# A change to a kernel

A Trainium2 kernel in Tile. Each change is traced through the code before it is run; then its result is given, and at the end why.

## The inputs

From the reference program:

~~~python
D_MODEL = 1024
BATCH = 1
SEQ = 256
DEPTH = 2
GRID_W = 64
CTX_LEN = 256
HEAD_DIM = 64
ROPE_THETA = 10000.0
A_HEADS = 8
A_KV_HEADS = 2
Q_BLOCK = 128
NA_HEADS = 8
NA_WIN_R = 8
NA_WIN_C = 16
ML_HEADS = 4
ML_HEAD_DIM = 128
ML_CHUNK = 64
N_BRANCH = 3
BRANCH_W = 512
N_GROUPS = 4
EXPERTS_PER_GROUP = 8
N_EXPERTS = N_GROUPS * EXPERTS_PER_GROUP
TOP_K = 2
D_EXPERT = 256
EPS = 1e-6
NEG_INF = -1e30
IN_SPLITS = (
    A_HEADS * HEAD_DIM, A_KV_HEADS * HEAD_DIM, A_KV_HEADS * HEAD_DIM,
    NA_HEADS * HEAD_DIM, NA_HEADS * HEAD_DIM, NA_HEADS * HEAD_DIM,
    ML_HEADS * ML_HEAD_DIM, ML_HEADS * ML_HEAD_DIM, ML_HEADS * ML_HEAD_DIM, ML_HEADS * ML_HEAD_DIM,
    2 * 2 * ML_HEADS,
    N_BRANCH * D_MODEL,
)
IN_WIDTH = sum(IN_SPLITS)
kernel_name = 'hybrid_gqa_natten_mlstm_hmoe_dit'
_drawn_inputs = setup_inputs
def setup_inputs(seed: int = 0) -> dict:
    key = jax.random.key(seed)
    ks = jax.random.split(key, 24)
    f32 = jnp.float32
    nrm = lambda k, shape, s: jax.random.normal(k, shape, f32) * s
    b_ml_i = nrm(ks[11], (DEPTH, 2, ML_HEADS), 0.1)
    b_ml_f = 3.0 + 3.0 * jax.random.uniform(ks[12], (DEPTH, 2, ML_HEADS), f32)
    return {
        'x': nrm(ks[0], (BATCH, SEQ, D_MODEL), 1.0),
        'c': nrm(ks[1], (BATCH, D_MODEL), 1.0),
        'ctx': nrm(ks[2], (BATCH, CTX_LEN, D_MODEL), 1.0),
        'c_ctx': nrm(ks[3], (D_MODEL,), 1.0),
        'w_mod': nrm(ks[4], (DEPTH, D_MODEL, 6 * D_MODEL), 0.5 * D_MODEL ** -0.5),
        'b_mod': nrm(ks[5], (DEPTH, 6 * D_MODEL), 0.02),
        'g_norm': 1.0 + nrm(ks[6], (DEPTH, 2, D_MODEL), 0.02),
        'w_in': nrm(ks[7], (DEPTH, D_MODEL, IN_WIDTH), D_MODEL ** -0.5),
        'b_merge': nrm(ks[8], (DEPTH, N_BRANCH, D_MODEL), 0.02),
        'g_qk': 1.0 + nrm(ks[9], (DEPTH, 4, HEAD_DIM), 0.02),
        'rpb': nrm(ks[10], (DEPTH, NA_HEADS, 2 * NA_WIN_R - 1, 2 * NA_WIN_C - 1), 0.1),
        'b_mlstm': jnp.stack([b_ml_i, b_ml_f], axis=2),
        'g_ml': 1.0 + nrm(ks[13], (DEPTH, ML_HEADS * ML_HEAD_DIM), 0.02),
        'w_branch': nrm(ks[14], (DEPTH, N_BRANCH, BRANCH_W, D_MODEL), BRANCH_W ** -0.5),
        'w_out': nrm(ks[15], (DEPTH, D_MODEL, D_MODEL), D_MODEL ** -0.5),
        'w_group': nrm(ks[16], (DEPTH, D_MODEL, N_GROUPS), D_MODEL ** -0.5),
        'b_group': nrm(ks[17], (DEPTH, N_GROUPS), 0.01),
        'w_router': nrm(ks[18], (DEPTH, D_MODEL, N_EXPERTS), D_MODEL ** -0.5),
        'b_router': nrm(ks[19], (DEPTH, N_EXPERTS), 0.01),
        'w_gate_up': nrm(ks[20], (DEPTH, N_EXPERTS, D_MODEL, 2 * D_EXPERT), D_MODEL ** -0.5),
        'w_down': nrm(ks[21], (DEPTH, N_EXPERTS, D_EXPERT, D_MODEL), D_EXPERT ** -0.5),
    }
def setup_inputs(seed=0):
    import zlib
    import numpy as np
    out = dict(_drawn_inputs(seed))
    spreads = {}
    factors = {'g_norm': 3.071,
     'b_merge': 8.0,
     'g_qk': 8.0,
     'rpb': 8.0,
     'g_ml': 8.0,
     'b_group': 8.0,
     'b_router': 7.69}
    for name, (base, spread) in spreads.items():
        noise = np.random.default_rng([zlib.crc32(name.encode()), seed]).standard_normal(out[name].shape)
        drawn = base * np.exp(spread * noise) if base else spread * noise
        out[name] = jnp.asarray(drawn.astype(out[name].dtype))
    for name, factor in factors.items():
        out[name] = (out[name] * factor).astype(out[name].dtype)
    return out
~~~

## The kernel

This version passes the check below. Parts that the changes do not touch are left out, as marked.

~~~python
from contextlib import ExitStack
import numpy as np
import concourse.bass as bass
import concourse.tile as tile
from concourse import mybir
from concourse._compat import with_exitstack
from concourse.masks import make_identity
F32 = mybir.dt.float32
F32R = mybir.dt.float32r
BF16 = mybir.dt.bfloat16
I32 = mybir.dt.int32
AF = mybir.ActivationFunctionType
ALU = mybir.AluOpType
AX = mybir.AxisListType
PSUM = bass.MemoryType.PSUM
DEPTH = 2
D = 1024
LAT = 256
CTX = 256
N = LAT + CTX
KT = D // 128
EPS = 1e-6
# ... lines 23 to 29 stand in the diff
    def __init__(self, tiles, per):
        self.tiles, self.per = tiles, per
    def __getitem__(self, k):
        return self.tiles[k // self.per][:, k % self.per]
@with_exitstack
def tile_backbone(ctx: ExitStack, tc: tile.TileContext, T, out):
    nc = tc.nc
    const = ctx.enter_context(tc.tile_pool(name="const", bufs=1))
    slab = ctx.enter_context(tc.tile_pool(name="slab", bufs=1))
    wp = ctx.enter_context(tc.tile_pool(name="wp", bufs=1))
    tp = ctx.enter_context(tc.tile_pool(name="tp", bufs=1))
    ps = ctx.enter_context(tc.tile_pool(name="ps", bufs=1, space=PSUM))
    cnt = [0]
# ... lines 43 to 49 stand in the diff
        t = slab.tile([128, 2048], dtype, tag=tag, name=nm(tag), bufs=SB[tag])
        v = t[:, :n]
        if len(shape) == 2:
            v = v.rearrange("p (a b) -> p a b", b=shape[1])
        elif len(shape) == 3:
            v = v.rearrange("p (a b c) -> p a b c", b=shape[1], c=shape[2])
        return v
    def t2(shape, dtype=F32, tag="t2", bufs=4):
        return tp.tile([128] + list(shape), dtype, tag=tag, name=nm(tag), bufs=bufs)
    def bank(tag, bufs):
        return ps.tile([128, 512], F32, tag=tag, name=nm(tag), bufs=bufs)
    def pmm():
        return bank("mm", 4)
    def pat():
        return bank("at", 2)
    def ptr():
        return bank("tr", 1)
    def transposed(dst, src, use=None):
        dst, src = (x if isinstance(x, list) else [x] for x in (dst, src))
# ... lines 69 to 78 left out
    def pao():
        return bank("ao", 1)
    def a2(shape, dtype=F32):
        return t2(shape, dtype, tag="a2", bufs=4)
    stream = ["p"]
    def small(shape, dtype=F32, tag=None, bufs=1):
        n = int(np.prod(shape))
        w = max(n, 8)
        if tag is None:
            if n <= 8:
                tag, bufs, w = "s1" + stream[0], (12 if stream[0] == "p" else 2), 8
            else:
                tag, bufs, w = "sm" + stream[0], (7 if stream[0] == "p" else 4), 32
        t = tp.tile([128, w], dtype, tag=tag, name=nm(tag), bufs=bufs)
        v = t[:, :n]
        if len(shape) == 2:
            v = v.rearrange("p (a b) -> p a b", b=shape[1])
        elif len(shape) == 3:
            v = v.rearrange("p (a b c) -> p a b c", b=shape[1], c=shape[2])
        return v
    ctile = {}
    def cst(name, shape, dtype=F32):
# ... lines 101 to 103 left out
    ident = cst("ident", [128])
# ... lines 105 to 107 left out
    def load(name, shape, src, eng=None):
        t = cst(name, shape)
        (eng or nc.gpsimd).dma_start(t, src)
        return t
# ... lines 112 to 114 left out
    X = [None]
    def load_x(src, tag, nt, eng=nc.scalar):
        X[0] = slabs(tag, nt)
        n = X[0].per
        for i, t in enumerate(X[0].tiles):
            eng.dma_start(t, src[:, n * i:n * i + n, :nt])
    bmerge = load("bmerge", [DEPTH, 3, KT], T["bmerge"])
    gml = load("gml", [DEPTH, 4], T["gml"])
    gqkT = load("gqkT", [DEPTH, 4], T["gqkT"])
    bml = load("bml", [DEPTH, 16], T["bml"].partition_broadcast(128))
    cmask = load("cmask", [64], T["cmask"])
    mmask = cst("mmask", [2, 2, 256], BF16)
    nc.gpsimd.dma_start(mmask, T["mmask"])
    tri = t2([4, 128], tag="t2")
# ... lines 129 to 135 stand in the diff
        out=before, in0=iota8.unsqueeze(1).to_broadcast([128, 8, 8]), in1=iota8.unsqueeze(2).to_broadcast([128, 8, 8]),
        op=ALU.is_lt)
    iota32 = load("iota32", [32], T["iota32"])
    iotap = load("iotap", [1], T["iotap"])
    id32 = cst("id32", [32], F32R)
    nc.vector.tensor_copy(id32, tri[:, 2, 0:32])
    tribs = cst("tribs", [128], BF16)
    nc.vector.tensor_copy(tribs, tri[:, 3])
    onesb = cst("onesb", [128], BF16)
    nc.vector.memset(onesb, 1.0)
    powm = cst("powm", [8])
    nc.vector.memset(powm, -0.5)
    hbm = cst("hbm", [DEPTH, 3, KT])
# ... lines 149 to 153 left out
    th = small([KT, 2])
    nc.scalar.activation(th, cT, AF.Tanh, bias=0.0, scale=0.5)
    c2 = small([KT, 2])
    nc.vector.scalar_tensor_tensor(c2, th, 1.0, cT, op0=ALU.add, op1=ALU.mult)
    nc.vector.tensor_scalar(cpad[:, 0:16].rearrange("p (k v) -> p k v", v=2), c2, 0.5, None, op0=ALU.mult)
    WB = 3
    def wraw(src, shape):
        t = wp.tile([128, 2048], F32, tag="wraw", name=nm("wraw"), bufs=WB)
        v = t[:, :shape[0] * shape[1]].rearrange("p (a b) -> p a b", b=shape[1])
        nc.sync.dma_start(v, src)
        return v
# ... lines 165 to 171 left out
        for src in pieces:
            hi = wp.tile([128, 1024], F32R, tag="whi", name=nm("whi"), bufs=3)
            lo = wp.tile([128, 1024], F32R, tag="wlo", name=nm("wlo"), bufs=3)
# ... lines 175 to 182 left out
    modT = [cst(f"modT{l}", [48, 2]) for l in range(DEPTH)]
# ... lines 184 to 187 left out
        for kk in range(2):
# ... lines 189 to 198 left out
        nc.vector.tensor_reduce(dst, view, axis=AX.X, op=ALU.add)
# ... lines 200 to 204 left out
        for _ in range(n):
            if len(mods) > stop:
                mod_chunk(*mods.pop(0), acc)
    class Stats:
        def __init__(self, nt, split=True):
# ... lines 210 to 224 left out
        def cols(self, p):
# ... lines 226 to 247 left out
    def norm_scale(l, which, ks):
        part = 0 if which == 0 else 3
# ... lines 250 to 256 left out
    def modulate(l, which, k, A, dst, xk, r, nt):
        part = 0 if which == 0 else 3
        xn = a2([512])
        (nc.gpsimd if k % 2 else nc.vector).tensor_tensor(out=xn[:, :nt], in0=xk[:, :nt], in1=r[:, :nt], op=ALU.mult)
        for v_ in range(nt // 256):
# ... lines 262 to 276 left out
    def slabs(tag, nq, dtype=F32):
        per = 2048 // nq
        return Slabs([s8(tag, [per, nq], dtype) for _ in range(KT // per)], per)
    def split_psum(hi, lo, p):
        nc.scalar.copy(hi, p)
        nc.vector.tensor_sub(lo, p, hi.bitcast(F32))
    def prep(src):
        return wsplit(wraw(src, [KT, 256]), [KT, 256])
    def mixers(l, need_ctx, xsrc, stats):
# ... lines 286 to 288 left out
        def scaled(ks, A=None):
# ... lines 290 to 296 left out
        def shifted(ks, A=None):
# ... lines 298 to 328 left out
        if l == 0:
# ... lines 330 to 342 left out
                nc.sync.dma_start(x.tiles[i // 2][:, 2 * (i % 2):2 * (i % 2) + 2], T["xT"][:, 2 * i:2 * i + 2])
            wm = {4: mod_w(4, "h")}
            w0 = wraw(win[12], [KT, 256])
# ... lines 346 to 399 left out
        def proj_t(src, ntt, wid=256):
# ... lines 401 to 417 left out
        def proj_f(src, nt, use, hh=hh, hl=hl):
# ... lines 419 to 461 left out
        def to_T(parts, H, dst, gain, lat_gain):
            for p in range(H // 2):
                q = pmm()
                for t in range(2 * len(parts)):
                    src = parts[t // 2][:, t % 2, 2 * p:2 * p + 2, :].rearrange("p h d -> p (h d)")
# ... lines 467 to 487 left out
        def attention(qT, kTv, vof, bias, yh, yl):
            def part(p, o, lat):
                k0, nkt = (0, 4) if lat else (2, 2)
                q0, nk = 128 * k0, 128 * nkt
                for qt in range(2):
                    PT = tp.tile([128, 2, 4, 128], F32, tag="PT", name=nm("PT"), bufs=PTB)
                    q = slice(q0 + 128 * qt, q0 + 128 * qt + 128)
                    S = [pat()[:, :nk] for _ in range(2)]
# ... lines 496 to 505 left out
                    if lat:
                        P = [a2([512]) for _ in range(2)]
                    else:
                        P = a2([512])
                        P = [P[:, 0:256], P[:, 256:512]]
# ... lines 511 to 542 left out
        def merge(br, yh, yl, G=None):
            for c in range(4):
                wb = wsplit(wraw(T["wbr"][l, br, c], [4, 256]), [4, 256])
                def branch(i, g):
                    f = 2 * c + i
                    bp = pmm()
                    cc = slice(128 * i, 128 * i + 128)
# ... lines 550 to 607 left out
        nc.scalar.activation(ab, ab, AF.Exp, bias=0.0, scale=-1.0)
        nc.scalar.activation(ab, ab, AF.Ln, bias=1.0, scale=1.0)
# ... lines 610 to 642 left out
        def gate_rows(h):
            nG[h] = tp.tile([128, 2, 512], F32, tag="PT", name=nm("nG"), bufs=PTB)
            for d in range(2):
                gp = pao()
# ... lines 647 to 655 left out
        def scan_tiles(h, lat):
# ... lines 657 to 659 left out
            W = s8(("y", "y", "mg")[unit[0] % 3], [2, 2, 512])
# ... lines 661 to 678 left out
            for j in range(2):
                t = tb + j
                S = pat() if lat else Sb[:, 256 * j:256 * j + 256]
# ... lines 682 to 694 left out
            for j in range(2):
                P = W[:, j, 0, :nk]
# ... lines 697 to 780 left out
        def bias(p, qt):
# ... lines 782 to 792 left out
        w0 = []
# ... lines 794 to 799 left out
        xT = X[0]
# ... lines 801 to 808 left out
        for c in range(4):
            wh, wl = wsplit(w0[c], [KT, 256]) if c < len(w0) else prep(T["wout"][l, c])
            for i in range(2):
                f = 2 * c + i
                p = pmm()
                cc = slice(128 * i, 128 * i + 128)
                for k in range(KT):
                    mm3(p[:, :nq], wh[k][:, cc], wl[k][:, cc], mh[k][:, :nq], ml[k][:, :nq], k == 0, k == KT - 1)
                for v_ in range(nq // 256):
                    s = slice(256 * v_, 256 * v_ + 256)
                    nc.vector.scalar_tensor_tensor(
                        xT[f][:, s], p[:, s], modT[l][:, 16 + f, v_:v_ + 1], xT[f][:, s], op0=ALU.mult, op1=ALU.add)
                st.step(xT[f])
                rt.step(xT[f], f)
# ... lines 823 to 867 stand in the diff
            mt = tp.tile([128, 4, 256], F32, tag="PT", name=nm("mt"), bufs=PTB).rearrange("p a b -> p (a b)")
            w = mt[:, 0:288].rearrange("p (k e) -> p k e", e=36)
            nc.gpsimd.dma_start(w, T["wr"][l])
            br = mt[:, 936:972]
            nc.gpsimd.dma_start(br, T["br"][l].partition_broadcast(128))
            self.lg = mt[:, 0:144].rearrange("p (t e) -> p t e", e=36)
            self.A = norm_scale(l, 1, slice(0, KT))
            self.c = mt[:, 864:936].rearrange("p (v e) -> p v e", e=36)
            self.wA = []
            cp = pat()
            for v_ in range(nt // 256):
                wa = mt[:, 288 * (v_ + 1):288 * (v_ + 2)].rearrange("p (k e) -> p k e", e=36)
                nc.vector.tensor_tensor(
                    out=wa, in0=w, in1=self.A[:, :, v_:v_ + 1].to_broadcast([128, KT, 36]), op=ALU.mult)
                self.wA.append(wa)
                for k in range(KT):
                    nc.tensor.matmul(
                        cp[:, 36 * v_:36 * v_ + 36], lhsT=modT[l][:, 24 + k, v_:v_ + 1].to_broadcast([128, 128]),
                        rhs=w[:, k], start=(k == 0), stop=(k == KT - 1))
                nc.vector.tensor_tensor(out=self.c[:, v_], in0=cp[:, 36 * v_:36 * v_ + 36], in1=br, op=ALU.add)
        def step(self, xk, k):
            ntt = self.nt // 128
            for t in range(ntt):
                nc.tensor.matmul(
                    self.ps[:, 36 * t:36 * t + 36], lhsT=xk[:, 128 * t:128 * t + 128], rhs=self.wA[t // 2][:, k],
                    start=(k == 0 and t == 0), stop=(k == KT - 1 and t == ntt - 1))
        def finish(self, st):
            ntt = self.nt // 128
            r = self.r = st.cols(self.ps[:, 256:256 + 2 * ntt])
            lg = self.lg[:, :ntt]
            nc.vector.tensor_tensor(
                out=lg, in0=self.ps[:, :36 * ntt].rearrange("p (t e) -> p t e", e=36),
                in1=r.unsqueeze(2).to_broadcast([128, ntt, 36]), op=ALU.mult)
            for v_ in range(self.nt // 256):
                c = slice(2 * v_, 2 * v_ + 2)
                nc.vector.tensor_tensor(
                    out=lg[:, c], in0=lg[:, c], in1=self.c[:, v_:v_ + 1].to_broadcast([128, 2, 36]), op=ALU.add)
            return self.lg
    def first_max(src, shape, iota_b, red_shape):
        mx = small(red_shape)
        nc.vector.tensor_reduce(mx, src, axis=AX.X, op=ALU.max)
        full = [128] + list(shape)
        eq = small(shape)
        nc.vector.tensor_tensor(out=eq, in0=src, in1=mx.unsqueeze(2).to_broadcast(full), op=ALU.is_equal)
        nc.vector.scalar_tensor_tensor(eq, eq, -64.0, iota_b, op0=ALU.mult, op1=ALU.add)
        ix = small(red_shape)
        nc.vector.tensor_reduce(ix, eq, axis=AX.X, op=ALU.min)
        nc.vector.tensor_tensor(out=eq, in0=eq, in1=ix.unsqueeze(2).to_broadcast(full), op=ALU.is_equal)
        return mx, eq
# ... lines 917 to 928 stand in the diff
        gmx, goh = first_max(lgg, [ntt, 4], iota4, [ntt])
        le = t2([512])[:, :ntt * 32].rearrange("p (t g e) -> p t g e", t=ntt, g=4)
        nc.vector.tensor_tensor(
            out=le, in0=lg[:, :ntt, 4:36].rearrange("p t (g e) -> p t g e", g=4),
            in1=goh.unsqueeze(3).to_broadcast([128, ntt, 4, 8]), op=ALU.mult)
        les = small([ntt, 8])
        nc.vector.tensor_reduce(les, le.rearrange("p t g e -> p t e g"), axis=AX.X, op=ALU.add)
        big = [128, ntt, 8, 8]
        lj, li = les.unsqueeze(2).to_broadcast(big), les.unsqueeze(3).to_broadcast(big)
        ge, gt = (t2([512])[:, :ntt * 64].rearrange("p (t i j) -> p t i j", t=ntt, i=8) for _ in range(2))
        nc.vector.tensor_tensor(out=ge, in0=lj, in1=li, op=ALU.is_ge)
        nc.vector.tensor_tensor(out=gt, in0=lj, in1=li, op=ALU.is_gt)
        nc.vector.tensor_tensor(
            out=ge, in0=ge, in1=before.unsqueeze(1).to_broadcast(big), op=ALU.mult)
        nc.vector.tensor_tensor(out=ge, in0=ge, in1=gt, op=ALU.max)
        place = small([ntt, 8])
        nc.vector.tensor_reduce(place, ge, axis=AX.X, op=ALU.add)
        oh = small([ntt, 8])
        nc.vector.tensor_scalar(oh, place, 2.0, None, op0=ALU.is_lt)
        sel = tp.tile([128, 4, 32], BF16, tag="sel", name=nm("sel"), bufs=1)
        gb = goh.unsqueeze(3).to_broadcast([128, ntt, 4, 8])
        nc.vector.tensor_tensor(
            out=sel[:, :ntt].rearrange("p t (g e) -> p t g e", g=4), in0=gb,
            in1=oh.unsqueeze(2).to_broadcast([128, ntt, 4, 8]), op=ALU.mult)
# ... lines 953 to 961 stand in the diff
        key = rw[:, :ntt, 64:96]
        nc.vector.scalar_tensor_tensor(key, sel[:, :ntt], 1024.0, rkv, op0=ALU.mult, op1=ALU.add)
        ge = small([ntt, 4])
        nc.vector.tensor_tensor(out=ge, in0=lgg, in1=gmx.unsqueeze(2).to_broadcast([128, ntt, 4]), op=ALU.subtract)
        nc.scalar.activation(ge, ge, AF.Exp)
        pg = small([ntt])
        nc.vector.tensor_reduce(pg, ge, axis=AX.X, op=ALU.add)
        m1 = small([ntt])
        nc.vector.tensor_reduce(m1, les, axis=AX.X, op=ALU.max)
        pe = small([ntt, 8])
        nc.vector.tensor_tensor(out=pe, in0=les, in1=m1.unsqueeze(2).to_broadcast([128, ntt, 8]), op=ALU.subtract)
# ... lines 973 to 975 left out
        nc.vector.tensor_reduce(den, pe, axis=AX.X, op=ALU.add)
# ... lines 977 to 990 left out
        rwT = tp.tile([128, 512], F32R, tag="ropet", name=nm("rwT"), bufs=1)
        nc.vector.tensor_copy(rwT[:96, :nt], tq[:96, :nt])
        mx = small([1])
        nc.vector.tensor_reduce(mx, key, axis=AX.XY, op=ALU.max)
# ... lines 995 to 1000 left out
        for i in range(ntt // 2):
            hth.append(s8("h", [2, D], F32R))
            htl.append(s8("h", [2, D], F32R))
        for g in range(4):
            hk = []
            for k in (2 * g, 2 * g + 1):
                hk.append(t2([512]))
                modulate(l, 1, k, rt.A[:, k], hk[-1], xT[k], r, nt)
            for i in range(ntt // 2):
                q = pmm()
                for j in range(2):
                    for n_ in range(2):
                        o = 256 * j + 128 * n_
                        nc.tensor.transpose(
# ... lines 1015 to 1163 stand in the diff
                w = s8("qkv", [KT, 256])
                nc.sync.dma_start(w, T["wmod"][mods[0]])
                mod_chunk(*mods.pop(0), pat, w)
        top = nc.values_load(mi[0:1, 0:1], min_val=0, max_val=2048,
                             skip_runtime_bounds_check_because="the key is 1024 + a rank below 512, or a rank")
        with tc.If(top >= 1024 + CAP):
            over = t2([512])[:, :ntt * 32].rearrange("p (t e) -> p t e", e=32)
            nc.vector.tensor_scalar(over, key, float(1024 + CAP), None, op0=ALU.is_ge)
            nc.vector.tensor_tensor(out=dw[:, :ntt], in0=dw[:, :ntt], in1=over, op=ALU.mult)
            ec = mt[:, 512:544]
            nc.vector.tensor_copy(ec, iota32)
            hT = Slabs([s8("mg", [4, N]) for _ in range(2)], 4)
            for t in range(ntt):
                for k in range(KT):
                    q = ptr()
                    c = slice(128 * k, 128 * k + 128)
# ... lines 1180 to 1224 stand in the diff
                    nxt[0].step(xT[f])
            else:
                for f in range(0, KT, 2):
                    emit(f)
        return nxt[0]
    st, rt = mixers(0, True, T["xT"], None)
    st = moe(0, N, st, rt)
    sp = ctx.enter_context(tc.tile_pool(name="spill", bufs=1, space=bass.MemoryType.DRAM))
    xs = sp.tile([128, KT, N], F32, name="xs")
    for i in range(2):
        nc.scalar.dma_start(xs[:, 4 * i:4 * i + 4], X[0].tiles[i])
    st, rt = mixers(1, False, xs, st)
    moe(1, LAT, st, rt)
def _pack(inputs):
    a = {k: np.asarray(v) for k, v in inputs.items()}
    P = 128
    def kmaj(w):
        return np.ascontiguousarray(w.reshape(w.shape[0] // P, P, w.shape[1]).transpose(1, 0, 2))
    T = {}
# ... lines 1244 to 1263 left out
    aq = np.concatenate([np.arange(64 * h, 64 * h + 64) for h in A_ORDER])
    cols = np.concatenate([
        np.arange(512, 768), aq, np.arange(1280, 2304), np.arange(768, 1280),
        np.arange(3328 + 256, 3840), np.arange(2304, 3328), np.arange(3840, 4352), np.arange(4368, 7440)])
    assert len(cols) == 28 * 256
    T["win"] = np.ascontiguousarray(
        w[:, :, cols].reshape(DEPTH, KT, P, 28, 256).transpose(0, 3, 2, 1, 4))
    pc = np.concatenate([np.arange(3328, 3328 + 256), np.arange(4352, 4368)])
    T["winp"] = np.ascontiguousarray(w[:, :, pc].reshape(DEPTH, KT, P, 272).transpose(0, 2, 1, 3))
    wb = a["w_branch"].copy()
    wb[:, 0] = a["w_branch"][:, 0][:, aq]
    T["wbr"] = np.ascontiguousarray(wb.reshape(DEPTH, 3, 4, P, 4, 256).transpose(0, 1, 4, 3, 2, 5))
    T["wout"] = np.ascontiguousarray(a["w_out"].reshape(DEPTH, KT, P, 4, 256).transpose(0, 3, 2, 1, 4))
    T["wr"] = np.ascontiguousarray(
# ... lines 1278 to 1286 stand in the diff
    C = {}
    t = np.arange(LAT)
    row, col = (t // 64).astype(np.float32), (t % 64).astype(np.float32)
    inv = np.float32(10000.0) ** (-np.arange(16, dtype=np.float32) / np.float32(16))
    ang = np.concatenate([row[:, None] * inv, col[:, None] * inv], axis=-1).astype(np.float32)
    cs = np.stack([np.cos(ang), np.sin(ang)], axis=1).astype(np.float32)
    C["rope"] = np.ascontiguousarray(cs.reshape(2, 128, 2, 32).transpose(1, 0, 2, 3))
    c = np.arange(64)
    st = np.clip(c - 8, 0, 48)
    ok = (c[None] >= st[:, None]) & (c[None] < st[:, None] + 16)
    cm = np.where(ok, 0.0, NEG).astype(np.float32)
    C["cmask"] = np.concatenate([cm, cm], axis=0)
    s = np.arange(256)
    mm = np.zeros((2, 2, 128, 256), np.float32)
    for qt in range(2):
        q = np.arange(128) + 128 * qt
        mm[qt, 0] = np.where(s[None] <= q[:, None], 0.0, -NEG)
        mm[qt, 1] = np.where(s[None] >= q[:, None], 0.0, -NEG)
    C["mmask"] = np.ascontiguousarray(mm.transpose(2, 0, 1, 3)).astype(mybir.dt.np(BF16))
    p = np.arange(128)
# ... lines 1307 to 1322 stand in the diff
    }
    out = nc.dram_tensor("out_x", (128, KT, LAT), F32, kind="ExternalOutput").ap()
    with tile.TileContext(nc, schedule_with_timeline_sim=True) as tc:
        tile_backbone(tc, T, out)
    r = run_bass_kernel_spmd(nc, [{"in_" + n: v for n, v in arrays.items()}], core_ids=[0])
    y = np.asarray(r.results[0]["out_x"])
    return np.ascontiguousarray(y.transpose(2, 1, 0).reshape(1, LAT, D))
~~~

## The check

Each version is built for the chip and then run in the instruction-level simulator with its race detector on. The run must end, and the outputs must be finite and agree with the reference within bounds. A version can fail by a data race, a semaphore race, a deadlock, NaN or inf, wrong values, a read of memory that it has not written, or a refusal by the build. The simulator fills memory that was never written with NaN and refuses most reads of bytes that still belong to an earlier tile. Tile gives a tile its slot at its first write; tiles of one tag take their slots in the order in which the code first writes them, while other ready work may be reordered; a deadlock over slots is found when the kernel is built.

## Change 1, to the kernel above

~~~diff
--- before.py
+++ after.py
@@ -23,7 +23,7 @@
 NEG = -1e30
 E_NUM = 32
 DE = 256
-CAP = 64
+CAP = 32
 PTB = 3
 A_ORDER = (0, 4, 1, 5, 2, 6, 3, 7)
 class Slabs:
@@ -43,7 +43,7 @@
     def nm(p):
         cnt[0] += 1
         return f"{p}_{cnt[0]}"
-    SB = {"h": 4, "mg": 2, "qkv": 6, "y": 2}
+    SB = {"h": 4, "mg": 2, "qkv": 6, "y": 3}
     def s8(tag, shape, dtype=F32):
         n = int(np.prod(shape))
         assert n <= 2048
@@ -129,7 +129,7 @@
     nc.gpsimd.dma_start(tri, T["tri"])
     trib = cst("trib", [2, 128], BF16)
     nc.vector.tensor_copy(trib, tri[:, 0:2])
-    iota64 = load("iota64", [64], T["iota64"])
+    iotas = load("iotas", [CAP], T["iotas"])
     iota8 = load("iota8", [8], T["iota8"])
     before = cst("before", [8, 8])
     nc.vector.tensor_tensor(
@@ -823,45 +823,37 @@
         start_fetch(l, nq)
         return st, rt
     fetched, slot_tags, lead = {}, [], []
-    last_pair = E_NUM // 2 - 1
+    NQ = E_NUM // 4
     def start_fetch(l, nt):
+        fetched.clear()
         if nt == N:
-            slot_tags[:] = ["qkv"] * 4 + ["mg"] * 2 + ["wraw"] * 3
+            slot_tags[:] = ["qkv"] * 4 + ["wraw"] * 3
+            fetch_up(l, 0, range(4))
         else:
             slot_tags[:] = ["qkv"] * 4 + ["mg", "y"] + ["qkv"] + ["h"] * 2 + ["wraw"] * 2 + ["mg", "wraw"] + ["whi", "wlo"] * 3
-        for hf in range(1 if nt == N else 2):
-            fetch_up(l, 0, (hf,))
-            fetch_up(l, 1, (hf,))
-        if nt != N:
+            fetch_up(l, 0)
+            fetch_up(l, 1)
             fetch_down(l, 0)
-    def fetch_slots(k, n):
+    def fetch_slot(src):
         def slot(k):
             tag = slot_tags.pop(0)
             if tag not in ("mg", "y"):
                 slot_tags.append(tag)
             if tag not in ("wraw", "whi", "wlo"):
-                return s8(tag, [k, n])
-            t = wp.tile([128, k * n], F32R if tag != "wraw" else F32, tag=tag, name=nm(tag), bufs=WB)
-            return (t.bitcast(F32) if tag != "wraw" else t).rearrange("p (a b) -> p a b", b=n)
+                return s8(tag, [k, 512])
+            t = wp.tile([128, k * 512], F32R if tag != "wraw" else F32, tag=tag, name=nm(tag), bufs=WB)
+            return (t.bitcast(F32) if tag != "wraw" else t).rearrange("p (a b) -> p a b", b=512)
         h = 2 if slot_tags[0] in ("whi", "wlo") else 1
-        return Slabs([slot(k // h) for _ in range(h)], k // h)
-    def fill(w, src, cols=slice(None)):
+        w = Slabs([slot(4 // h) for _ in range(h)], 4 // h)
         for i, t in enumerate(w.tiles):
-            nc.sync.dma_start(t[:, :, cols], src[:, w.per * i:w.per * i + w.per, cols])
-    def fetch_up(l, pr, hfs=(0, 1)):
-        if pr <= last_pair:
-            gu = fetched.setdefault(("up", pr), [[None, None], [None, None]])
-            for hf in hfs:
-                for e in range(2):
-                    gu[e][hf] = fetch_slots(4, 512)
-                    fill(gu[e][hf], T["wgu"][l, 2 * pr + e, :, 4 * hf:4 * hf + 4])
-    def fetch_down(l, pr):
-        if pr <= last_pair:
-            wd = fetched["down", pr] = [fetch_slots(2, D) for _ in range(2)]
-            halves = [slice(0, 512), slice(512, D)] if pr == last_pair else [slice(None)]
-            for cols in halves:
-                for e in range(2):
-                    fill(wd[e], T["wdn"][l, 2 * pr + e], cols)
+            nc.sync.dma_start(t, src[:, w.per * i:w.per * i + w.per])
+        return w
+    def fetch_up(l, q, ks=range(KT)):
+        if q < NQ:
+            fetched.setdefault(("up", q), []).extend(fetch_slot(T["wgu"][l, q, k]) for k in ks)
+    def fetch_down(l, q):
+        if q < NQ:
+            fetched["down", q] = [[fetch_slot(T["wdn"][l, q, cc, kk]) for kk in range(2)] for cc in range(2)]
     class Router:
         def __init__(self, l, nt):
             self.l, self.nt, self.ps = l, nt, pat()
@@ -917,12 +909,12 @@
     def moe(l, nt, st, rt):
         xT = X[0]
         ntt = nt // 128
-        npair = E_NUM // 2
+        ns = nt // 256
         lg = rt.finish(st)
         if l == 0:
             mod_fill(5)
-            fetch_up(l, 0, (1,))
-            fetch_up(l, 1, (1,))
+            fetch_up(l, 0, range(4, KT))
+            fetch_up(l, 1)
             fetch_down(l, 0)
         iota4 = iota8[:, 0:4].unsqueeze(1).to_broadcast([128, ntt, 4])
         lgg = lg[:, :ntt, 0:4]
@@ -953,9 +945,9 @@
         rk = pat()
         rkv = rk[:, :ntt * 32].rearrange("p (t e) -> p t e", e=32)
         for t in range(ntt):
-            for j in range(t + 1):
+            for j in range(2 * (t // 2), t + 1):
                 nc.tensor.matmul(
-                    rkv[:, t], lhsT=(tribs if j == t else onesb), rhs=sel[:, j], start=(j == 0), stop=(j == t))
+                    rkv[:, t], lhsT=(tribs if j == t else onesb), rhs=sel[:, j], start=(j % 2 == 0), stop=(j == t))
         mt = tp.tile([128, 4, 256], F32, tag="PT", name=nm("mt"), bufs=PTB).rearrange("p a b -> p (a b)")
         rw = mt[:, 0:384].rearrange("p (t e) -> p t e", e=96)
         dw = mt[:, 384:512].rearrange("p (t e) -> p t e", e=32)
@@ -1015,149 +1007,148 @@
                             q[:, o:o + 128], hk[n_][:, 256 * i + 128 * j:256 * i + 128 * j + 128], ident)
                 c = slice(256 * g, 256 * g + 256)
                 split_psum(hth[i][:, :, c], htl[i][:, :, c], q.rearrange("p (j c) -> p j c", j=2))
-        ys = {}
-        Cs = {}
+        ys, Cs, ths = {}, {}, {}
         nxt = [None]
-        def combine(pairs):
-            if l == 0 and pairs[-1] == npair - 1:
+        def combine(q):
+            if l == 0 and q == NQ - 1:
                 nxt[0] = Stats(nt, False)
             for f in range(KT):
                 p = pmm()
-                n_ = 0
-                for pr in pairs:
+                for v_ in range(ns):
+                    c = slice(256 * v_, 256 * v_ + 256)
                     for part in range(2):
                         nc.tensor.matmul(
-                            p[:, :nt], lhsT=ys[pr][:, part, 128 * f:128 * f + 128], rhs=Cs[pr][:, :nt],
-                            start=(n_ == 0), stop=(n_ == 2 * len(pairs) - 1))
-                        n_ += 1
-                for v_ in range(nt // 256):
+                            p[:, c], lhsT=ys[q, v_][:, part, 128 * f:128 * f + 128], rhs=Cs[q][:, c],
+                            start=(part == 0), stop=(part == 1))
+                for v_ in range(ns):
                     c = slice(256 * v_, 256 * v_ + 256)
                     nc.vector.scalar_tensor_tensor(
                         xT[f][:, c], p[:, c], modT[l][:, 40 + f, v_:v_ + 1], xT[f][:, c], op0=ALU.mult, op1=ALU.add)
                 if nxt[0] is not None:
                     nxt[0].step(xT[f])
-                if l == DEPTH - 1 and pairs[-1] == npair - 1 and f % 2 == 1:
+                if l == DEPTH - 1 and q == NQ - 1 and f % 2 == 1:
                     emit(f - 1)
         def emit(f):
             nc.sync.dma_start(out[:, f:f + 2], xT.tiles[0][:, f:f + 2])
-        def one_hots(q):
+        def one_hots(o):
             if nt == N:
                 t_ = wp.tile([128, 1024], F32R, tag="whi", name=nm("whi"), bufs=3)
             else:
                 t_ = tp.tile([128, 1024], F32R, tag="PT", name=nm("S"), bufs=PTB)
-            S = t_[:, :256 * ntt].rearrange("p (t e s) -> p t e s", t=ntt, e=4)
+            S = t_[:, :256 * ntt].rearrange("p (t e s) -> p t e s", t=ntt, e=8)
             for j in range(ntt):
                 nc.vector.tensor_tensor(
-                    out=S[:, j], in0=rw[:, j, 64 + 4 * q:68 + 4 * q].unsqueeze(2).to_broadcast([128, 4, 64]),
-                    in1=iota64.unsqueeze(1).to_broadcast([128, 4, 64]), op=ALU.is_equal)
-            return t_[:, :256 * ntt].rearrange("p (t n) -> p t n", t=ntt)
-        def gather(S, xe, k2):
+                    out=S[:, j], in0=rw[:, j, 64 + 8 * o:72 + 8 * o].unsqueeze(2).to_broadcast([128, 8, CAP]),
+                    in1=iotas.unsqueeze(1).to_broadcast([128, 8, CAP]), op=ALU.is_equal)
+            return t_[:, :256 * ntt].rearrange("p (v t n) -> p v t n", t=2, n=256)
+        def gather(S, v_, xe, k2):
             p = pmm()
             for k in (2 * k2, 2 * k2 + 1):
-                for t in range(ntt):
+                for t in range(2):
                     for part, ht in enumerate((hth, htl)):
                         nc.tensor.matmul(
                             p[:, 256 * (k % 2):256 * (k % 2) + 256],
-                            lhsT=ht[t // 2][:, t % 2, 128 * k:128 * k + 128], rhs=S[:, t],
-                            start=(t == 0 and part == 0), stop=(t == ntt - 1 and part == 1))
+                            lhsT=ht[v_][:, t, 128 * k:128 * k + 128], rhs=S[:, v_, t],
+                            start=(t == 0 and part == 0), stop=(t == 1 and part == 1))
             nc.scalar.copy(xe[:, 2 * k2:2 * k2 + 2], p.rearrange("p (k n) -> p k n", k=2))
         whs = tp.tile([128, 16], F32, tag="whs", name=nm("whs"), bufs=1)
         def scatter_mats(q):
-            sx = t2([4, 64], F32R)
-            nc.vector.tensor_copy(sx[:96], id32[:96, 4 * q:4 * q + 4].unsqueeze(2).to_broadcast([96, 4, 64]))
+            sx = t2([4, CAP], F32R)
+            nc.vector.tensor_copy(sx[:96], id32[:96, 4 * q:4 * q + 4].unsqueeze(2).to_broadcast([96, 4, CAP]))
             sx = sx.rearrange("p e s -> p (e s)")
             if nt == N:
-                ct = wp.tile([128, 1024], F32R, tag="wlo", name=nm("wlo"), bufs=3)
+                C = wp.tile([128, 1024], F32R, tag="wlo", name=nm("wlo"), bufs=3)
             else:
-                ct = t2([512], F32R)
-            for pi in range(2):
-                pr = 2 * q + pi
-                C = ct[:, nt * pi:nt * pi + nt]
-                Cs[pr] = C
-                kb = pao()
-                nc.tensor.matmul(
-                    kb[:, :nt], lhsT=sx[64:96, 128 * pi:128 * pi + 128], rhs=rwT[64:96, :nt], start=True, stop=True)
-                nc.vector.tensor_scalar(C[:, :nt], kb[:, :nt], iotap, None, op0=ALU.is_equal)
-                wbk = pao()
-                nc.tensor.matmul(
-                    wbk[:, :nt], lhsT=sx[0:64, 128 * pi:128 * pi + 128], rhs=rwT[0:64, :nt], start=True, stop=True)
-                junk = t2([512])
+                C = t2([512], F32R)
+            Cs[q] = C
+            kb = pao()
+            nc.tensor.matmul(kb[:, :nt], lhsT=sx[64:96], rhs=rwT[64:96, :nt], start=True, stop=True)
+            nc.vector.tensor_scalar(C[:, :nt], kb[:, :nt], iotap, None, op0=ALU.is_equal)
+            wbk = pao()
+            nc.tensor.matmul(wbk[:, :nt], lhsT=sx[0:64], rhs=rwT[0:64, :nt], start=True, stop=True)
+            junk = t2([512])
+            for v_ in range(ns):
+                c = slice(256 * v_, 256 * v_ + 256)
                 nc.vector.tensor_tensor_reduce(
-                    junk[:, :nt], wbk[:, :nt], C[:, :nt].bitcast(F32), 0.5, 0.0, ALU.mult, ALU.add, whs[:, pr:pr + 1])
-        def gate_up(pr, xe, gp, ks=range(KT)):
-            gu = fetched["up", pr]
+                    junk[:, c], wbk[:, c], C[:, c].bitcast(F32), 0.5, 0.0, ALU.mult, ALU.add,
+                    whs[:, 2 * q + v_:2 * q + v_ + 1])
+        def gate_up(q, xe, gps, ks=range(KT)):
             for k in ks:
-                for e in range(2):
-                    s0 = 128 * (pr % 2) + 64 * e
-                    nc.tensor.matmul(
-                        gp[64 * e:64 * e + 64], lhsT=xe[:, k, s0:s0 + 64], rhs=gu[e][k // 4][k % 4],
-                        start=(k == 0), stop=(k == KT - 1))
-        def swiglu(pr, gp):
+                w = fetched["up", q][k]
+                for v_ in range(ns):
+                    for e in range(4):
+                        s0 = 128 * (q % 2) + CAP * e
+                        nc.tensor.matmul(
+                            gps[v_][CAP * e:CAP * e + CAP], lhsT=xe[v_][:, k, s0:s0 + CAP], rhs=w[e],
+                            start=(k == 0), stop=(k == KT - 1))
+        def swiglu(q, v_, gp):
             th = a2([512])
             nc.scalar.activation(th[:, 0:256], gp[:, 0:256], AF.Tanh, bias=0.0, scale=0.5)
             nc.vector.scalar_tensor_tensor(
                 th[:, 0:256], th[:, 0:256], 1.0, gp[:, 0:256], op0=ALU.add, op1=ALU.mult)
             nc.vector.scalar_tensor_tensor(
-                th[:, 256:512], th[:, 0:256], whs[:, pr:pr + 1], gp[:, 256:512], op0=ALU.mult, op1=ALU.mult)
-            return th
-        def act_T(th):
-            q = ptr()
-            for i in range(2):
-                nc.tensor.transpose(q[:, 128 * i:128 * i + 128], th[:, 256 + 128 * i:384 + 128 * i], ident)
-            aT = t2([2, 256], tag="kva", bufs=2)[:, :, 0:128]
-            nc.scalar.copy(aT, q[:, 0:256].rearrange("p (a b) -> p a b", a=2))
+                th[:, 256:512], th[:, 0:256], whs[:, 2 * q + v_:2 * q + v_ + 1], gp[:, 256:512],
+                op0=ALU.mult, op1=ALU.mult)
+            ths[q, v_] = th
+        def act_T(q):
+            p = ptr()
+            for v_ in range(ns):
+                for i in range(2):
+                    c = 256 * v_ + 128 * i
+                    nc.tensor.transpose(p[:, c:c + 128], ths[q, v_][:, 256 + 128 * i:384 + 128 * i], ident)
+            aT = t2([ns, 2, 128], tag="kva", bufs=2)
+            nc.scalar.copy(aT, p[:, 0:nt].rearrange("p (v a b) -> p v a b", v=ns, a=2))
             return aT
-        def down(pr, aT):
-            wd = fetched.pop(("down", pr))
-            y = s8("mg", [2, D], F32R)
-            ys[pr] = y
+        def down(q, aT):
+            wd = fetched.pop(("down", q))
+            for v_ in range(ns):
+                ys[q, v_] = s8("mg", [2, D], F32R)
             for cc in range(2):
-                yp = pmm()
-                for kk in range(2):
-                    for e in range(2):
-                        nc.tensor.matmul(
-                            yp[64 * e:64 * e + 64], lhsT=aT[:, kk, 64 * e:64 * e + 64],
-                            rhs=wd[e][kk][:, 512 * cc:512 * cc + 512], start=(kk == 0), stop=(kk == 1))
                 c = slice(512 * cc, 512 * cc + 512)
-                split_psum(y[:, 0, c], y[:, 1, c], yp)
-            if pr % 2 == 1:
-                combine([pr - 1, pr])
-        def ahead(pr):
-            fetch_up(l, pr + 2)
-            fetch_down(l, pr + 1)
+                for v_ in range(ns):
+                    yp = pmm()
+                    for kk in range(2):
+                        for e in range(4):
+                            nc.tensor.matmul(
+                                yp[CAP * e:CAP * e + CAP], lhsT=aT[:, v_, kk, CAP * e:CAP * e + CAP],
+                                rhs=wd[cc][kk][e], start=(kk == 0), stop=(kk == 1))
+                    split_psum(ys[q, v_][:, 0, c], ys[q, v_][:, 1, c], yp)
         S = one_hots(0)
-        xe = s8("y", [KT, 256])
+        xe = [s8("y", [KT, 256]) for _ in range(ns)]
         scatter_mats(0)
-        gps = [pat(), pat()]
+        gps = [pat() for _ in range(ns)]
         for hf in range(2):
             for k2 in (2 * hf, 2 * hf + 1):
-                gather(S, xe, k2)
-            for pr in range(2):
-                gate_up(pr, xe, gps[pr], range(4 * hf, 4 * hf + 4))
-        pend = None
-        for q in range(8):
-            if q < 7:
-                S = one_hots(q + 1)
-                xe_next = s8("y", [KT, 256])
+                for v_ in range(ns):
+                    gather(S, v_, xe[v_], k2)
+            gate_up(0, xe, gps, range(4 * hf, 4 * hf + 4))
+        for q in range(NQ):
+            o = q // 2
+            if q % 2 == 0 and o < 3:
+                S = one_hots(o + 1)
+                xe_next = []
             if q > 0:
-                scatter_mats(q)
-            for pi in range(2):
-                pr = 2 * q + pi
-                if pend is not None:
-                    aT = act_T(pend[1])
-                ahead(pr)
-                gp = gps[pi] if q == 0 else pat()
-                if q > 0:
-                    gate_up(pr, xe, gp)
-                th = swiglu(pr, gp)
-                if pend is not None:
-                    down(pend[0], aT)
-                pend = pr, th
-                if q < 7:
-                    gather(S, xe_next, 2 * pi)
-                    gather(S, xe_next, 2 * pi + 1)
-            xe = xe_next
-        down(pend[0], act_T(pend[1]))
+                aT = act_T(q - 1)
+                gps = [pat() for _ in range(ns)]
+                gate_up(q, xe, gps)
+            for v_ in range(ns):
+                swiglu(q, v_, gps[v_])
+            fetch_up(l, q + 2)
+            fetch_down(l, q + 1)
+            if q > 0:
+                down(q - 1, aT)
+                combine(q - 1)
+            if q + 1 < NQ:
+                scatter_mats(q + 1)
+            if o < 3:
+                if ns == 2 or q % 2 == 0:
+                    xe_next.append(s8("y", [KT, 256]))
+                for k2 in range(4) if ns == 2 else (2 * (q % 2), 2 * (q % 2) + 1):
+                    gather(S, len(xe_next) - 1, xe_next[-1], k2)
+                if q % 2 == 1:
+                    xe = xe_next
+        down(NQ - 1, act_T(NQ - 1))
+        combine(NQ - 1)
         if l == 0:
             lead.append((prep(T["win"][1, 12]), norm_scale(1, 0, slice(0, KT))))
             for _ in range(5):
@@ -1180,45 +1171,47 @@
                     nc.tensor.matmul(q[:, :128], lhsT=hth[t // 2][:, t % 2, c].bitcast(F32), rhs=ident, start=True, stop=False)
                     nc.tensor.matmul(q[:, :128], lhsT=htl[t // 2][:, t % 2, c].bitcast(F32), rhs=ident, start=False, stop=True)
                     nc.vector.tensor_copy(hT[k][:, 128 * t:128 * t + 128], q[:, :128])
-            with tc.For_i(0, E_NUM, 1) as e:
-                g0 = wraw(T["wgu"][l, bass.ds(e, 1), :, 0:4].rearrange("o p k n -> (o p) k n"), [4, 512])
-                g1 = wraw(T["wgu"][l, bass.ds(e, 1), :, 4:8].rearrange("o p k n -> (o p) k n"), [4, 512])
-                w0 = wraw(T["wdn"][l, bass.ds(e, 1)].rearrange("o p k n -> (o p) k n"), [2, 1024])
-                wq = small([32])
-                nc.vector.tensor_scalar(wq, ec, 0.0, 0.5, op0=ALU.is_equal, op1=ALU.mult)
-                nc.vector.tensor_scalar(ec, ec, -1.0, None, op0=ALU.add)
-                pickd = t2([512])[:, :ntt * 32].rearrange("p (t e) -> p t e", e=32)
-                nc.vector.tensor_tensor(
-                    out=pickd, in0=dw[:, :ntt], in1=wq.unsqueeze(1).to_broadcast([128, ntt, 32]), op=ALU.mult)
-                wt = small([ntt])
-                nc.vector.tensor_reduce(wt, pickd, axis=AX.X, op=ALU.add)
-                aT = s8("y", [2, 512])
-                for t in range(ntt):
-                    gp = pat()
-                    for k in range(KT):
-                        nc.tensor.matmul(
-                            gp, lhsT=hT[k][:, 128 * t:128 * t + 128], rhs=(g0, g1)[k // 4][:, k % 4],
-                            start=(k == 0), stop=(k == KT - 1))
-                    th = t2([512])
-                    nc.scalar.activation(th[:, 0:256], gp[:, 0:256], AF.Tanh, bias=0.0, scale=0.5)
-                    nc.vector.scalar_tensor_tensor(
-                        th[:, 0:256], th[:, 0:256], 1.0, gp[:, 0:256], op0=ALU.add, op1=ALU.mult)
-                    nc.vector.scalar_tensor_tensor(
-                        th[:, 256:512], th[:, 0:256], wt[:, t:t + 1], gp[:, 256:512], op0=ALU.mult, op1=ALU.mult)
-                    q = ptr()
-                    for i in range(2):
-                        nc.tensor.transpose(q[:, 128 * i:128 * i + 128], th[:, 256 + 128 * i:384 + 128 * i], ident)
-                    nc.scalar.copy(aT[:, :, 128 * t:128 * t + 128], q[:, 0:256].rearrange("p (a b) -> p a b", a=2))
-                for f in range(KT):
-                    p = pmm()
-                    for kk in range(2):
-                        nc.tensor.matmul(
-                            p[:, :nt], lhsT=w0[:, kk, 128 * f:128 * f + 128], rhs=aT[:, kk, :nt],
-                            start=(kk == 0), stop=(kk == 1))
-                    for v_ in range(nt // 256):
-                        c = slice(256 * v_, 256 * v_ + 256)
+            with tc.For_i(0, NQ, 1) as q4:
+                for e in range(4):
+                    g0, g1 = (wraw(
+                        T["wgu"][l, bass.ds(q4, 1), 4 * hf:4 * hf + 4, :, e].rearrange("o k p n -> p (o k) n"), [4, 512])
+                        for hf in range(2))
+                    w0 = wraw(T["wdn"][l, bass.ds(q4, 1), :, :, :, e].rearrange("o c k p n -> p (o c k) n"), [4, 512])
+                    wq = small([32])
+                    nc.vector.tensor_scalar(wq, ec, 0.0, 0.5, op0=ALU.is_equal, op1=ALU.mult)
+                    nc.vector.tensor_scalar(ec, ec, -1.0, None, op0=ALU.add)
+                    pickd = t2([512])[:, :ntt * 32].rearrange("p (t e) -> p t e", e=32)
+                    nc.vector.tensor_tensor(
+                        out=pickd, in0=dw[:, :ntt], in1=wq.unsqueeze(1).to_broadcast([128, ntt, 32]), op=ALU.mult)
+                    wt = small([ntt])
+                    nc.vector.tensor_reduce(wt, pickd, axis=AX.X, op=ALU.add)
+                    aT = s8("y", [2, 512])
+                    for t in range(ntt):
+                        gp = pat()
+                        for k in range(KT):
+                            nc.tensor.matmul(
+                                gp, lhsT=hT[k][:, 128 * t:128 * t + 128], rhs=(g0, g1)[k // 4][:, k % 4],
+                                start=(k == 0), stop=(k == KT - 1))
+                        th = t2([512])
+                        nc.scalar.activation(th[:, 0:256], gp[:, 0:256], AF.Tanh, bias=0.0, scale=0.5)
                         nc.vector.scalar_tensor_tensor(
-                            xT[f][:, c], p[:, c], modT[l][:, 40 + f, v_:v_ + 1], xT[f][:, c], op0=ALU.mult, op1=ALU.add)
+                            th[:, 0:256], th[:, 0:256], 1.0, gp[:, 0:256], op0=ALU.add, op1=ALU.mult)
+                        nc.vector.scalar_tensor_tensor(
+                            th[:, 256:512], th[:, 0:256], wt[:, t:t + 1], gp[:, 256:512], op0=ALU.mult, op1=ALU.mult)
+                        q = ptr()
+                        for i in range(2):
+                            nc.tensor.transpose(q[:, 128 * i:128 * i + 128], th[:, 256 + 128 * i:384 + 128 * i], ident)
+                        nc.scalar.copy(aT[:, :, 128 * t:128 * t + 128], q[:, 0:256].rearrange("p (a b) -> p a b", a=2))
+                    for f in range(KT):
+                        p = pmm()
+                        for kk in range(2):
+                            nc.tensor.matmul(
+                                p[:, :nt], lhsT=w0[:, 2 * (f // 4) + kk, 128 * (f % 4):128 * (f % 4) + 128], rhs=aT[:, kk, :nt],
+                                start=(kk == 0), stop=(kk == 1))
+                        for v_ in range(nt // 256):
+                            c = slice(256 * v_, 256 * v_ + 256)
+                            nc.vector.scalar_tensor_tensor(
+                                xT[f][:, c], p[:, c], modT[l][:, 40 + f, v_:v_ + 1], xT[f][:, c], op0=ALU.mult, op1=ALU.add)
             if nxt[0] is not None:
                 nxt[0].n = 0
                 for f in range(KT):
@@ -1278,9 +1271,9 @@
         np.concatenate([a["w_group"], a["w_router"]], axis=2).reshape(DEPTH, KT, P, 36).transpose(0, 2, 1, 3))
     T["br"] = np.ascontiguousarray(np.concatenate([a["b_group"], a["b_router"]], axis=1))
     T["wgu"] = np.ascontiguousarray(
-        a["w_gate_up"].reshape(DEPTH, E_NUM, KT, P, 512).transpose(0, 1, 3, 2, 4))
+        a["w_gate_up"].reshape(DEPTH, 8, 4, KT, P, 512).transpose(0, 1, 3, 4, 2, 5))
     T["wdn"] = np.ascontiguousarray(
-        a["w_down"].reshape(DEPTH, E_NUM, 2, P, D).transpose(0, 1, 3, 2, 4))
+        a["w_down"].reshape(DEPTH, 8, 4, 2, P, 2, 512).transpose(0, 1, 5, 3, 4, 2, 6))
     T.update(_constants())
     return T
 def _constants():
@@ -1307,16 +1300,16 @@
     C["tri"] = np.ascontiguousarray(np.stack(
         [(p[:, None] <= p[None]), (p[:, None] >= p[None]), (p[:, None] % 32 == p[None]), (p[:, None] < p[None])],
         axis=1).astype(np.float32))
-    C["iota64"] = np.tile(np.arange(64, dtype=np.float32) + 1024, (128, 1))
+    C["iotas"] = np.tile(np.arange(CAP, dtype=np.float32) + 1024, (128, 1))
     C["iota32"] = np.tile(np.arange(32, dtype=np.float32), (128, 1))
     C["iota8"] = np.tile(np.arange(8, dtype=np.float32), (128, 1))
-    C["iotap"] = (np.arange(128) % 64 + 1024).astype(np.float32).reshape(128, 1)
+    C["iotap"] = (np.arange(128) % CAP + 1024).astype(np.float32).reshape(128, 1)
     return C
 def kernel(**inputs):
     import concourse.bacc as bacc
     from concourse.bass_utils import run_bass_kernel_spmd
     arrays = _pack(inputs)
-    nc = bacc.Bacc("TRN2", target_bir_lowering=False, num_devices=1)
+    nc = bacc.Bacc("TRN2", target_bir_lowering=False, num_devices=1, dynamic_dma_scratch_size=4096)
     T = {
         n: nc.dram_tensor("in_" + n, v.shape, mybir.dt.from_np(v.dtype), kind="ExternalInput").ap()
         for n, v in arrays.items()
~~~

### Trace

1. The hunks, in order:
   - `CAP` 64→32.
   - `SB["y"]` 2→3.
   - `iota64` becomes `iotas`, `CAP` wide.
   - Fetching is regrouped into slots of four experts × 512 columns, with `NQ`=8.
   - `moe` has `ns`, and the late fetches use the new signatures.
   - The rank matmuls restart every two token tiles.
   - One-hots, gather, scatter, gate_up, swiglu, act_T, down, combine and the main loop run on quads of experts per half `v_`.
   - The overflow loop runs 8×4 with new DRAM views.
   - `wgu` and `wdn` are repacked, and `iotas` and `iotap` follow `CAP`.
   - The DMA scratch is set to 4096.

2. Space. One more "y" slab is 2048 × 4 = 8192 bytes per partition. `iotas` is 128 bytes smaller than `iota64`. The default carveout is 16 KiB according to the Trainium skill (SBUF), so `dynamic_dma_scratch_size=4096` returns 12288 bytes. The net change is about 4.1 KiB freed. "kva" at `[ns, 2, 128]` is at most 512 floats, as `[2, 256]` was. Does the smaller ring fit the gpsimd loads? The printed ones are plain loads such as `tri` and `wr`, with one long run per partition, and no printed line exceeds the ring.

3. Packing. `wgu` is [2,8,KT,128,4,512], so `T["wgu"][l, q, k]` is [128,4,512] and `w[e]` is expert 4q+e, rows k. `wdn` reshapes to (DEPTH,8,4,2,P,2,512) and transposes (0,1,5,3,4,2,6), giving [l,q,cc,kk,p,e,512]. `down` indexes `wd[cc][kk][e]`, which agrees. A slot is 4×512 = 2048 elements. With whi/wlo, h=2 and per=2, so `Slabs` sends e=2,3 to the second tile.

4. Ranks. For t=0, j=0. For t=1, j=0,1. For t=2, j=2 with start. For t=3, j=2,3. Every first j is even, so `start=(j % 2 == 0)` marks exactly the first matmul of each t. A later start clears the bank's bits only, and earlier columns are finished, so their data stays. Ranks are now per 256 tokens, and an unselected key stays below 1024.

5. One-hots and gather. `S` is 8×32 = 256 per token tile, 1024 floats for N, which fills the whi tile exactly. The view (v t n) gives tile 2v+t, matching `ht[v_][:, t]`. Columns of `xe[v_]` are 32×(expert in octet)+rank. `gate_up` takes `s0 = 128 * (q % 2) + CAP * e`: q=0 gives 0..96, q=1 gives 128..224, and q=7 (octet 3) gives 128..224, which are experts 28..31. Correct.

6. PSUM for `gate_up`. Four open groups share one bank at partitions 0, 32, 64 and 96, interleaved over k. Would one start destroy another's sum? The Trainium skill (PSUM) gives the zero region as bank × written 32-partition quadrant, and `gps[v_][CAP * e:CAP * e + CAP]` fills precisely one quadrant each. The groups are independent. The TensorE page lists 0/32/64/96 as output starts, so column tile 96 with M=32 is legal. All have row tile 0 with K=128, so different row tiles do not arise. `down` has the same form.

7. Scatter. `sx` is 4×32 = 128 columns. `kb` row 32e+s carries expert 4q+e's key, and `iotap` is p%32+1024. The weight sum per half goes to `whs[:, 2 * q + v_]`, at most column 15 of 16. On layer 1 the odd columns are neither written nor read. `combine` multiplies `ys[q, v_]` by `Cs[q][:, c]` for that half only. Two column groups in one bank run one after another, each start=(part==0), and so keep their data.

8. "y" slots on layer 0. `xe` takes two. q=0 appends a third. Does q=1 deadlock on a fourth? The loop writes `gate_up(q, xe, gps)` for q=1 before `xe_next.append(...)`, and that is the last use of octet 0, so both old slabs come free. q=2 appends with one free, and q=3 appends after `gate_up(3)`. Closed. On layer 1 one "y" is a weight slot (k=5 of quad 0), `xe` is the second and `xe_next` the third.

9. Weight slots on layer 0. Fetch order is up0, up1, down0, up2, down1, up3; use order is gate_up 0, gate_up 1, down 0, gate_up 2, down 1. They are the same sequence. The ring is 4 qkv + 3 wraw: up0 k0–3 qkv, k4–6 wraw, k7 qkv. If only four qkv are free, k7 waits for k0, which `gate_up(0, xe, gps, range(4 * hf, ...))` reads first, without needing k7. Each later tile likewise waits only on an earlier use. The last requests, q=8, are stopped by `if q < NQ`.

10. Weight slots on layer 1. up0 takes qkv4, mg, y, qkv, h. up1 takes h, wraw2, mg, wraw, then three whi/wlo pairs. down0 takes four qkv, and waits at most for gate_up(0). The mg slots are read by gate_up(0) and gate_up(1), both written before `down(0)` first writes `ys[0, 0]` in mg. `fetched.clear()` prevents the layer-0 lists from being extended under the same keys.

11. Other tags:
   - mg on layer 0: `ys[q, 0]` and `ys[q, 1]` fill both, and `combine(q)` follows `down(q)` before the next pair.
   - a2: `ths` holds two, and `act_T(q - 1)` is written before `swiglu(q)`.
   - "at": two banks, `gps` of q waits for swiglu of q−1, already written.
   - t2 on layer 1: C[q] and C[q+1] plus sx and junk make four; C[q−1] is freed by `combine(q - 1)` before `scatter_mats(q + 1)`.
   - whi holds S[o+1] after S[o]'s gathers; wlo holds at most two C, of three.
   - PT on layer 1: `mt` and at most two S.

12. `act_T` reads `p[:, 0:nt]` as (v a b): 512 = 2·2·128 and 256 = 1·2·128. All columns are written by 2·ns transposes. The split of `ys` writes `[:, 0, c]` and `[:, 1, c]` for both cc before `combine`.

13. Overflow loop. `over` uses 1024+CAP, matching what the gather dropped. Twelve `wraw` tiles per trip rotate over three slots, and each expert's three are read before the next expert's. `w0[:, 2 * (f // 4) + kk, 128 * (f % 4)...]` matches (c k) order; `ec` falls once per expert, 32 in all. Is "(o k)" mergeable when k is 4 of 8? o has length one, so its stride addresses nothing; the Trainium skill does not say how the builder treats it. This branch is built whether taken or not, so it is a residual risk, and not a shown fault.

14. Names. The printed uses of `iota64`, `npair`, `last_pair` and `fill` are all gone; left-out lines cannot be checked.

15. Weighing: no printed line yields a certain fault. The riskiest new access is the fourth "y" slab at q=1, closed by `gate_up(q, xe, gps)` standing before the append. The four open groups in one bank close on the quadrant rule. Residual doubt is the builder: the (o k) view, the smaller scratch, the 96 start. The forecast is a pass.

Verdict before the run: it passes the check (chance of passing: 75 in 100).

### Result

The version passed the check. It also gave the right result on a Trainium2 chip.

## Why change 1 passed

A near version deadlocked:

~~~text
DeadlockException: Deadlock detected!
Tile qkv_1072_6087 (needed by I-6088, InstDMACopy from kernel.py::848) is waiting for a slot of tag 'qkv' of pool 'slab' (bufs=6); all of that tag's slots are held by qkv_1002_5610, qkv_1003_5611, qkv_1048_5972, qkv_1049_5974, qkv_1050_5976, qkv_1051_5978.
Tile wraw_1076_6095 (needed by I-6096, InstDMACopy from kernel.py::848) is waiting for a slot of tag 'wraw' of pool 'wp' (bufs=3); all of that tag's slots are held by wraw_1069_6081, wraw_1070_6083, wraw_1071_6085.
Tile ao_1260_7018 (needed by I-7019, InstMatmult from kernel.py::1067) is waiting for a slot of tag 'ao' of pool 'ps' (bufs=1); all of that tag's slots are held by ao_1259_7015.
[cut]
~~~

From that version to this one:

~~~diff
--- before.py
+++ after.py
@@ -826,4 +826,5 @@
     NQ = E_NUM // 4
     def start_fetch(l, nt):
+        fetched.clear()
         if nt == N:
             slot_tags[:] = ["qkv"] * 4 + ["wraw"] * 3
@@ -875,5 +876,5 @@
                     nc.tensor.matmul(
                         cp[:, 36 * v_:36 * v_ + 36], lhsT=modT[l][:, 24 + k, v_:v_ + 1].to_broadcast([128, 128]),
-                        rhs=w[:, k], start=(k == 0), stop=True)
+                        rhs=w[:, k], start=(k == 0), stop=(k == KT - 1))
                 nc.vector.tensor_tensor(out=self.c[:, v_], in0=cp[:, 36 * v_:36 * v_ + 36], in1=br, op=ALU.add)
         def step(self, xk, k):
@@ -1080,5 +1081,5 @@
                         nc.tensor.matmul(
                             gps[v_][CAP * e:CAP * e + CAP], lhsT=xe[v_][:, k, s0:s0 + CAP], rhs=w[e],
-                            start=(k == 0), stop=True)
+                            start=(k == 0), stop=(k == KT - 1))
         def swiglu(q, v_, gp):
             th = a2([512])
@@ -1191,5 +1192,5 @@
                             nc.tensor.matmul(
                                 gp, lhsT=hT[k][:, 128 * t:128 * t + 128], rhs=(g0, g1)[k // 4][:, k % 4],
-                                start=(k == 0), stop=True)
+                                start=(k == 0), stop=(k == KT - 1))
                         th = t2([512])
                         nc.scalar.activation(th[:, 0:256], gp[:, 0:256], AF.Tanh, bias=0.0, scale=0.5)
~~~

The easiest break is layer 1's expert fetch. `fetch_up` uses `fetched.setdefault(("up", q), []).extend(...)`, and only "down" entries are popped. `fetched.clear()` empties the dictionary at each `start_fetch`. Without it, layer 1's `fetched["up", q][k]` still names layer 0's tiles for k 0 to 7, so those tiles have readers in layer 1 and cannot be released after layer 0's `gate_up`.

The message fits. Layer 0's ring is four qkv then three wraw. Held `qkv_1048`, `1049`, `1050`, `1051` are likely up0 k0–3 and `wraw_1069`, `1070`, `1071` likely k4–6. The waiting `qkv_1072` is then k7 and `wraw_1076` up1's k3, after three more qkv. Two older qkv tiles fill the six slots; their owner is not printed. The ao wait is likely downstream.

The deciding rule, from the code and the message: a tile keeps its slot until its last access, so a stale list entry that later code reads pins the slot. With the clear, k0's last reader is layer 0's `gate_up(0, ...)` and the ring turns.

The `stop=True` lines also differ, but the message does not point to them. The Trainium skill says `last_mm` has no observable effect on hardware. Neither difference was run alone.

The trace in hindsight. The forecast was right. Step 10 decides it: "`fetched.clear()` prevents the layer-0 lists from being extended under the same keys" is the line the near version lacked, though it does not draw the pinned slots from it, and step 15 names the "y" append as riskiest instead. Step 9's "If only four qkv are free, k7 waits for k0" matches the message.

One false count, step 9: "The last requests, q=8". `fetch_up(l, q + 2)` asks for 8 at q=6 and 9 at q=7; `if q < NQ` stops both. Step 1 also puts one-hots and gather on quads; `one_hots(o)` takes eight experts (`64 + 8 * o:72 + 8 * o`) and `gather` fills their 256 columns, as step 5 has it.

Step 2's ring fit and step 14's names rested partly on unseen lines. The build settles the (o k) view, the scratch size and the start at 96. Whether the overflow branch executed is not shown.

To carry over. When tiles are kept in a dictionary across layers and lists are grown with `setdefault(...).extend`, check that every key is emptied before the next layer, since indexing an old entry adds a late reader that pins its slot.
